# A change to a kernel

A Trainium2 kernel in raw Bass. Each change is traced through the code before it is run; then its result is given, and at the end why.

## The inputs

From the reference program:

~~~python
D_MODEL = 1024
BATCH = 1
SEQ = 512
DEPTH = 2
GRID_W = 64
CTX_LEN = 256
N_MIXERS = 2
NORM_EPS = 1e-6
MLA_HEADS = 8
QK_NOPE = 128
QK_ROPE = 64
V_DIM = 128
Q_LORA = 256
KV_LORA = 128
MLA_WIDTH = MLA_HEADS * V_DIM
MLA_IN_WIDTH = Q_LORA + KV_LORA + QK_ROPE + MLA_WIDTH
ROPE_AXIS_DIM = QK_ROPE // 2
ROPE_THETA = 10000.0
Q_BLOCK = 128
FOURIER_WIDTH = D_MODEL
FOURIER_GROUPS = 8
FOURIER_GROUP_DIM = FOURIER_WIDTH // FOURIER_GROUPS
N_MLA_LAYERS = (DEPTH + 1) // 2
N_FOURIER_LAYERS = DEPTH // 2
ADA_STD = 0.5 * D_MODEL ** -0.5
DEPTH_2 = 1
MOBA_HEADS = 8
MOBA_HEAD_DIM = 64
MOBA_BLOCK = 256
MOBA_TOPK = 3
MOBA_Q_CHUNK = 32
GLA_HEADS = 4
GLA_DK = D_MODEL // 2 // GLA_HEADS
GLA_DV = D_MODEL // GLA_HEADS
GLA_GATE_RANK = 16
GLA_GATE_TAU = 16.0
GLA_CHUNK = 64
T5_BUCKETS = 32
T5_MAX_DIST = 128
D_FF = 4 * D_MODEL
EPS = 1e-6
MOBA_WIDTH = MOBA_HEADS * MOBA_HEAD_DIM
GLA_K_WIDTH = GLA_HEADS * GLA_DK
GLA_V_WIDTH = GLA_HEADS * GLA_DV
D_IN = sum(IN_SPLIT_SIZES)
def setup_inputs(seed=0):
    out = dict(first_inputs(seed))
    for name, value in second_inputs(seed + 1).items():
        if name != "x":
            out[name + "_2"] = value
    return out
def setup_inputs(seed=0):
    import zlib
    import numpy as np
    out = dict(_drawn_inputs(seed))
    spreads = {}
    factors = {'ctx': 7.263,
     'norm_g': 8.0,
     'b_ada': 3.451,
     'mla_g_qa': 8.0,
     'mla_g_kva': 8.0,
     'moba_q_norm_g_2': 8.0,
     'moba_k_norm_g_2': 8.0,
     'gla_gate_bias_2': 4.037,
     'gla_out_norm_g_2': 3.493,
     't5_bias_2': 3.232}
    for name, (base, spread) in spreads.items():
        noise = np.random.default_rng([zlib.crc32(name.encode()), seed]).standard_normal(out[name].shape)
        drawn = base * np.exp(spread * noise) if base else spread * noise
        out[name] = jnp.asarray(drawn.astype(out[name].dtype))
    for name, factor in factors.items():
        out[name] = (out[name] * factor).astype(out[name].dtype)
    return out
~~~

## The kernel

This version passes the check below. Parts that the changes do not touch are left out, as marked.

~~~python
import math
from contextlib import ExitStack
import numpy as np
import concourse.bass as bass
from concourse import mybir
P = 128
T = 512
TC = 256
TK = T + TC
D = 1024
KC = D // P
TT = T // P
# ... lines 13 to 35 left out
A0, G1, HD, MO, FG, FZ, FO, MV, MQ, BM, GK, GG, BG, WO, FF = (
# ... lines 37 to 95 left out
def build(nc, d):
# ... lines 97 to 101 left out
    with ctx:
# ... lines 103 to 220 left out
        lo_done = sem("w_lo_done")
        tile_done = sem("tile_done")
# ... lines 223 to 277 left out
        gm_s, bm_e = sem("gate_moba"), sem("branch_moba")
# ... lines 279 to 298 left out
        def tile_no(t0, i, j, per=4):
            return t0 + j if i is None else per * i + (t0 + j)
# ... lines 301 to 312 left out
        def _(sp):
# ... lines 314 to 334 left out
            def load_tile(t0, i, j, src, k, per=4):
                if t0 or j >= 2:
                    sp.wait_ge(lo_done, tile_no(t0 - 1, i, j, per))
# ... lines 338 to 360 left out
            for r in range(6):
# ... lines 362 to 366 left out
                if r == 3:
                    sp.wait_ge(tile_done, 4)
# ... lines 369 to 372 left out
            def head_weights(i):
                for j in range(4):
                    sp.wait_ge(lo_done, tile_no(HD - 1, i, j))
# ... lines 376 to 400 left out
            with sp.Fori(0, 2) as i:
                for j in range(4):
                    load_tile(MQ, i, j, w[:, bass.ds(2 * P * i + (mw * (j // 2) + P * (j % 2)), P)], KC, 8)
                for j in range(4):
                    load_tile(MQ + 4, i, j, w[:, bass.ds(4 * P * i + (3 * mw + 2 * kw + vw + RANK + vw + P * j), P)], KC, 8)
# ... lines 406 to 438 left out
        def _(pool):
            def split_lo(t0, i, j, per=4):
                pool.wait_ge(hi_done, tile_no(t0 + 1, i, j, per))
                pool.tensor_tensor(WL[:, j, :], RAW[:, j % 2, :], f(WH[:, j, :]), ALU.subtract).then_inc(lo_done, 1)
# ... lines 443 to 486 left out
            for j in range(4):
                pool.wait_ge(v_lo, j + 1)
                split_lo(MQ, None, j)
            with pool.Fori(0, 2) as i:
                for j in range(4):
                    split_lo(MQ + 4, i, j, 8)
# ... lines 493 to 496 left out
                for j in range(4):
                    split_lo(MQ + 8, i, j, 8)
# ... lines 499 to 530 left out
        def _(act):
# ... lines 532 to 570 left out
            for j in range(4):
                act.wait_ge(tile_done, j + 1)
# ... lines 573 to 590 left out
            for r in range(8):
                act.wait_ge(tile_done, G1 + r + 1)
# ... lines 593 to 604 left out
            with act.Fori(0, 2) as i:
                def unit(j, u):
                    par = j % 2
                    if u == 5:
                        act.wait_ge(tile_done, tile_no(HD + 1, i, j))
# ... lines 610 to 625 left out
                def exps(j, q):
                    n = 16 * i + (4 * j + q)
                    act.wait_ge(s_max, n + 1)
                    act.activation(PA[:, q % 2, :], PB[:, (4 + 2 * (q % 2)) * T:(4 + 2 * (q % 2)) * T + TK], ACT.Exp, scale=MLA_SCALE,
                                   bias=NMAX[:, q % 2:q % 2 + 1], accum_out=PSUM_[:, q % 2:q % 2 + 1]).then_inc(s_exp, 1)
                def turned(j, q):
                    n = 16 * i + (4 * j + q)
                    act.wait_ge(t_mm, n + 1)
                    act.activation(PTH[:, :, q * P:(q + 1) * P], PB[:, 2 * T:2 * T + TK].rearrange("p (k n) -> p k n", n=P),
                                   ACT.Copy).then_inc(t_hi, 1)
# ... lines 636 to 646 left out
                exps(0, 0)
                exps(0, 1)
                for j in range(4):
# ... lines 650 to 657 left out
                    turned(j, 0)
                    if nxt:
                        unit(j + 1, 2)
                    exps(j, 2)
# ... lines 662 to 665 left out
                    turned(j, 1)
                    exps(j, 3)
# ... lines 668 to 671 left out
                    turned(j, 2)
                    if nxt:
                        exps(j + 1, 0)
                        if j:
                            unit(j, 5)
                    turned(j, 3)
                    if nxt:
                        exps(j + 1, 1)
# ... lines 680 to 700 left out
            with act.Fori(0, 2) as i:
                for j in range(4):
                    act.wait_ge(tile_done, tile_no(FG + 1, i, j))
                    act.activation(SG[:, 4 * i + j, :], bank(j), ACT.Silu)
                    split_hi(FG + 4, i, j)
            with act.Fori(0, 2) as i:
                def z_in(j):
                    act.wait_ge(tile_done, tile_no(FZ + 1, i, j))
# ... lines 709 to 713 left out
                    act.activation(ZH[:, j % 2, :], ZF[:, j % 2, :], ACT.Copy).then_inc(z_hi, 1)
                def a_in(j):
                    act.wait_ge(d_mm, 4 * i + (j + 1))
                    act.activation(AH[:, j % 2, :], PB[:, 4 * T:6 * T], ACT.Copy).then_inc(d_hi, 1)
                def y_in(j):
                    act.wait_ge(f_e, 4 * i + (j + 1))
                    act.activation(YH[:, 4 * i + j, :], E[:, j % 2, :], ACT.Copy).then_inc(f_hi, 1)
                z_in(0)
                z_in(1)
                a_in(0)
                z_in(2)
                a_in(1)
                y_in(0)
                z_in(3)
                a_in(2)
                y_in(1)
                a_in(3)
                y_in(2)
                y_in(3)
            fg = ROW["final_g"]
            with act.Fori(0, 2) as i:
                for j in range(4):
                    c = 4 * i + j
                    act.wait_ge(norm["h"], so_far(1, "h") + c + 1)
                    act.wait_ge(norm["acc"], so_far(1, "acc") + c + 1)
                    if j >= 2:
                        act.wait_ge(s2_acc, 4 * i + j)
                    else:
                        act.wait_ge(s2_acc, 4 * i + max(j, 1))
                    act.activation(E[:, j % 2, :], HT[:, c, :], ACT.Square, scale=COLS[:, bass.ds(4 * i + (fg + j), 1)])
                    act.activation(SQ[:, j % 2, :], HT[:, c, :], ACT.Square).then_inc(norm["sq"], 1)
                    split_hi(FO + 4, i, j)
            act.wait_ge(s2_mix, 1)
            act.activation(RS[:], RS[:], ACT.Sqrt, scale=1.0 / D, bias=DUMMY[:, 1:2]).then_inc(norm["sqrt"], 1)
            act.activation(SQ[:, 0, :], bank(4), ACT.Sqrt, scale=1.0 / D, bias=EPST[:]).then_inc(r1_sqrt, 1)
            for c in range(KC):
                act.wait_ge(norm["e"], so_far(1, "e") + c + 1)
                act.activation(UH[:, c, :], E[:, c % 2, :], ACT.Copy).then_inc(norm["hi"], 1)
            for m in range(TT):
                act.wait_ge(tile_done, MV + m + 1)
                act.activation(VH[:, m, :], bank(m), ACT.Copy).then_inc(v_hi, 1)
            for j in range(4):
                split_hi(MQ, None, j)
            with act.Fori(0, 2) as i:
                def gate(j, b):
                    act.wait_ge(tile_done, tile_no(MQ + 5, i, j, 8))
                    act.activation(MX[:, 4 * i + j, :], bank(b), ACT.Copy).then_inc(gm_s, 1)
                    split_hi(MQ + 8, i, j, 8)
                act.wait_ge(o_lo, 4 * i + HEADS)
                for j in range(4):
                    act.wait_ge(tile_done, tile_no(MQ + 1, i, j, 8))
                    if j >= 2:
                        act.wait_ge(q_ss, 4 * i + (j - 1))
                    act.activation(SQ[:, j % 2, :], bank(j), ACT.Square).then_inc(q_sq, 1)
                    split_hi(MQ + 4, i, j, 8)
                act.wait_ge(q_ss, 4 * i + 4)
                act.activation(RROW[:], bank(4), ACT.Sqrt, scale=1.0 / MD, bias=EPST[:]).then_inc(q_rt, 1)
                gate(0, 6)
                for j in range(4):
                    act.wait_ge(q_e, 4 * i + (j + 1))
                    act.activation(QKH[:, j, :], E[:, j % 2, :], ACT.Copy).then_inc(q_hi, 1)
                gate(1, 7)
                def exps(m, q):
                    act.wait_ge(s_max, 16 * i + (M0 + 4 * m + q + 1))
                    x, w = q, (q + 1) * P
                    act.activation(MP[:, m_slot(q)], MP[:, m_slot(q)], ACT.Exp, bias=MSTAT[:, x:x + 1],
                                   accum_out=MSTAT[:, 4 + x:5 + x]).then_inc(s_exp, 1)
                def turned(m, q):
                    act.wait_ge(t_mm, 16 * i + (M0 + 4 * m + q + 1))
                    act.activation(MTH[:, 0:q + 1, q * P:(q + 1) * P],
                                   bank(6 + q % 2, (q + 1) * P).rearrange("p (k n) -> p k n", n=P), ACT.Copy).then_inc(t_hi, 1)
                def output(m):
                    rows = slice(MD * (m % 2), MD * (m % 2 + 1))
                    act.wait_ge(o_mm, 4 * i + (HEADS + m + 1))
                    act.activation(YH[rows, 2 * i + m // 2, :], bank(m % 2)[rows, :], ACT.Copy).then_inc(o_hi, 1)
                exps(0, 0)
# ... lines 790 to 807 stand in the diff
                act.activation(MX[:, c, :], MX[:, c, :], ACT.Sigmoid).then_inc(gm_s, 1)
            act.wait_ge(s_low, 32)
            act.activation(LWH[:], LWR[:], ACT.Copy).then_inc(l_hi, 1)
            for j in range(4):
                act.wait_ge(tile_done, BM + j + 1)
                split_hi(GK, None, j)
                if j == 1:
                    act.wait_ge(l_mm, 1)
                    act.activation(GLO[:], bank(7)[0:RANK, :], ACT.Copy).then_inc(l_cp, 1)
            gb = ROW["gate_bias"]
            for h in range(GH):
                act.wait_ge(l_min, h + 1)
                act.activation(BT[:, h, :], bank(h), ACT.Abs, bias=COLS[:, gb + h:gb + h + 1]).then_inc(l_abs, 1)
            act.wait_ge(l_abs, GH)
            act.activation(BT[:], BT[:], ACT.Exp, scale=-1.0).then_inc(l_abs, 1)
            act.wait_ge(l_abs, GH + 1)
            act.activation(BT[:], BT[:], ACT.Ln, bias=1.0).then_inc(l_ln, 1)
            with act.Fori(0, 2) as i:
                for j in range(4):
                    act.wait_ge(tile_done, tile_no(GK + 1, i, j, 12))
                    act.activation(GQK[:, j, :], bank(j), ACT.Copy).then_inc(g_raw, 1)
                    split_hi(GK + 4, i, j, 12)
                def decays(hh):
                    n = 2 * i + hh
                    act.activation(EB[:], BT[:, n, :], ACT.Exp, scale=1.0 / TAU).then_inc(g_ex, 1)
                    act.activation(EN[:], BT[:, n, :], ACT.Exp, scale=-1.0 / TAU).then_inc(g_ex, 1)
                    act.activation(DEC[:, hh, :].unsqueeze(2), BT[:, n, :].rearrange("p (n c) -> p n c", c=CH)[:, :, CH - 1:CH],
                                   ACT.Exp, scale=1.0 / TAU).then_inc(g_ex, 1)
                def operands(hh):
                    n = 2 * i + hh
                    act.wait_ge(g_e, 4 * i + (2 * hh + 1))
                    act.activation(QDH[hh][:], E[:, 0, :], ACT.Copy).then_inc(g_hi, 1)
                    act.wait_ge(g_e, 4 * i + (2 * hh + 2))
                    if hh:
                        act.wait_ge(at_mm, n)
                    act.activation(KIH[:], E[:, 1, :], ACT.Copy).then_inc(g_hi, 1)
                    act.wait_ge(kd_d, n + 1)
                    act.activation(SQ[:, 0, :], SQ[:, 0, :], ACT.Exp, scale=1.0 / TAU).then_inc(kd_x, 1)
                def attention(hh):
                    n = 2 * i + hh
                    act.wait_ge(am_f, n + 1)
                    act.activation(AMH[:], AMF[:], ACT.Copy).then_inc(am_hi, 1)
                    act.wait_ge(kd_t, n + 1)
                    act.activation(KDH[:], bank(1).rearrange("p (k n) -> p k n", n=P), ACT.Copy).then_inc(kd_hi, 1)
                def states(hh):
                    act.wait_ge(st_f, 2 * i + (hh + 1))
                    act.activation(SH[:], SALL[:], ACT.Copy).then_inc(st_hi, 1)
                def squares(hh):
                    for x in range(2):
                        act.wait_ge(go_mm, 4 * i + (2 * hh + x + 1))
                        act.activation(SQ[:, x, :], bank(2 + x), ACT.Square).then_inc(go_sq, 1)
                def out_gate(j, b):
                    act.wait_ge(tile_done, tile_no(GK + 9, i, j, 12))
                    act.activation(SG[:, 4 * i + j, :], bank(b), ACT.Copy).then_inc(y_s, 1)
                    split_hi(GK + 12, i, j, 12)
                def root_silu(hh):
                    n = 2 * i + hh
                    act.wait_ge(go_ss, n + 1)
                    if hh:
                        act.wait_ge(y_e, 4 * i + 2)
                    act.activation(E[:, 0, :], bank(4 if hh else 1), ACT.Sqrt, scale=1.0 / DV, bias=EPST[:]).then_inc(go_rt, 1)
                    act.activation(SG[:, bass.ds(4 * i + 2 * hh, 2), :], SG[:, bass.ds(4 * i + 2 * hh, 2), :], ACT.Silu).then_inc(g_si, 1)
                act.wait_ge(b_done, GH)
                decays(0)
                operands(0)
                for hh in range(2):
                    for m in range(TT):
                        if m % 2:
                            act.wait_ge(tile_done, tile_no(GK + 4 + 2 * hh, i, m // 2 + 1, 12))
                        else:
                            act.wait_ge(gv_mm, 4 * i + (2 * hh + m // 2 + 1))
                        act.activation(GVH[:, m, hh * DV:(hh + 1) * DV], bank(4 + m, DV, DV * hh), ACT.Copy).then_inc(gv_hi, 1)
                    for j in range(2 * hh, 2 * hh + 2):
                        split_hi(GK + 8, i, j, 12)
                attention(0)
                decays(1)
                operands(1)
                out_gate(0, 2)
# ... lines 886 to 898 left out
            with act.Fori(0, 2) as i:
                for j in range(4):
                    act.wait_ge(tile_done, tile_no(GG + 1, i, j))
                    act.activation(GSIG[:, 4 * i + j, :], bank(j), ACT.Sigmoid).then_inc(gg_s, 1)
                    split_hi(GG + 4, i, j)
            with act.Fori(0, 2) as i:
                for j in range(4):
                    c = 4 * i + j
                    act.wait_ge(tile_done, tile_no(BG + 1, i, j))
# ... lines 908 to 920 left out
            def quarter(i):
                t0 = FF + 48 * (i is None)
                at8 = lambda k: 24 + k if i is None else 8 * i + k
                for b in range(8):
                    j = b % 4
                    act.wait_ge(tile_done, tile_no(t0 + (b // 4) * 4 + 1, i, j, 16))
# ... lines 927 to 933 left out
                for b in range(8 if i is not None else 4):
                    j = b % 4
                    act.wait_ge(tile_done, tile_no(t0 + 8 + (b // 4) * 4 + 1, i, j, 16))
# ... lines 937 to 944 left out
        def _(v):
# ... lines 946 to 1020 left out
            v.wait_ge(tile_done, 4)
# ... lines 1022 to 1041 left out
            with v.Fori(0, 2) as i:
# ... lines 1043 to 1064 left out
                def turned(j, q):
                    n = 16 * i + (4 * j + q)
                    v.wait_ge(t_hi, n + 1)
                    v.tensor_tensor(PTL[:, :, q * P:(q + 1) * P], PB[:, 2 * T:2 * T + TK].rearrange("p (k n) -> p k n", n=P),
                                    f(PTH[:, :, q * P:(q + 1) * P]), ALU.subtract).then_inc(t_lo, 1)
# ... lines 1070 to 1094 left out
                for j in range(4):
# ... lines 1096 to 1104 left out
                    turned(j, 0)
# ... lines 1106 to 1113 left out
                    turned(j, 1)
# ... lines 1115 to 1122 left out
                    turned(j, 2)
# ... lines 1124 to 1128 left out
                    turned(j, 3)
# ... lines 1130 to 1134 left out
            def residual(n, t0, gate):
                with v.Fori(0, 2) as i:
                    for j in range(4):
                        c = 4 * i + j
                        v.wait_ge(tile_done, tile_no(t0 + 1, i, j))
                        v.scalar_tensor_tensor(HT[:, c, :], bank(j), gate[:, bass.ds(4 * i + (16 + j), 1)], HT[:, c, :], ALU.mult, ALU.add)\
# ... lines 1141 to 1197 left out
                y_in(2)
                y_in(3)
            residual(1, FO, ADAL[1])
            fg, g1 = ROW["final_g"], ROW["norm1"]
            link(v.tensor_tensor(MULC[:], COLS[:, fg:fg + 8], COLS[:, g1:g1 + 8], ALU.mult))
            v.memset(DUMMY[:, 1:2], EPS * EPS)
            v.wait_ge(norm["ss"], so_far(1, "ss") + 1)
            v.wait_ge(s2_ss, 1)
            link(v.tensor_copy(RS[:], bank(4)))
            v.scalar_tensor_tensor(RS[:], RS[:], EPS, bank(5), ALU.mult, ALU.add).then_inc(s2_mix, 1)
            rstd(1)
            for c in range(KC + 1):
                if c < KC:
                    if c >= 2:
                        v.wait_ge(norm["lo"], so_far(1, "lo") + c - 1)
                    v.scalar_tensor_tensor(E[:, c % 2, :], HT[:, c, :], MULC[:, c:c + 1], RS[:], ALU.mult, ALU.mult).then_inc(norm["e"], 1)
                if c >= 1:
                    m = c - 1
                    v.wait_ge(norm["hi"], so_far(1, "hi") + c)
                    v.tensor_tensor(UL[:, m, :], E[:, m % 2, :], f(UH[:, m, :]), ALU.subtract).then_inc(norm["lo"], 1)
            v.wait_ge(norm["lo"], so_far(1, "lo") + KC)
            v.wait_ge(r1_sqrt, 1)
            link(v.reciprocal(SQ[:, 0, :], SQ[:, 0, :]))
            for c in range(KC):
                v.scalar_tensor_tensor(HT[:, c, :], HT[:, c, :], COLS[:, fg + c:fg + c + 1], SQ[:, 0, :], ALU.mult, ALU.mult)
            for m in range(TT):
                v.wait_ge(v_hi, m + 1)
                v.tensor_tensor(VL[:, m, :], bank(m), f(VH[:, m, :]), ALU.subtract).then_inc(v_lo, 1)
            v.wait_ge(s_bias, 16)
            with v.Fori(0, 2) as i:
                steps.loop(i, 36)
                v.wait_ge(q_rt, i + 1)
                v.reciprocal(RROW[:], RROW[:]).then_inc(q_rs, 1)
                def normed(j):
                    v.wait_ge(q_sp, 4 * i + (j + 1))
                    if j >= 2:
                        v.wait_ge(q_lo, 4 * i + (j - 1))
                    link(v.tensor_scalar(E[:, j % 2, :], bank(j), QGAIN[:] if j < 2 else COLS[:, ROW["k_norm"]:ROW["k_norm"] + 1], None,
                                         ALU.mult))
                    v.tensor_tensor(E[:, j % 2, :], bank(5 - j % 2), E[:, j % 2, :], ALU.mult).then_inc(q_e, 1)
                def low(j):
                    v.wait_ge(q_hi, 4 * i + (j + 1))
                    v.tensor_tensor(QKL[:, j, :], E[:, j % 2, :], f(QKH[:, j, :]), ALU.subtract).then_inc(q_lo, 1)
                normed(0)
                normed(1)
                low(0)
                normed(2)
                low(1)
                normed(3)
                low(2)
                low(3)
                def top(m, q):
                    x, w = q, (q + 1) * P
                    v.wait_ge(s_mm, 16 * i + (M0 + 4 * m + q + 1))
                    link(v.tensor_tensor(MP[:, m_slot(q)], bank(4 + q % 2, w), BIAS[:, 4 * i + m, T - w:T], ALU.add))
                    v.reduce_max(MSTAT[:, x:x + 1], MP[:, m_slot(q)], AX, negate=True).then_inc(s_max, 1)
                def scale(m, q):
                    x, w = q, (q + 1) * P
                    v.wait_ge(s_exp, 16 * i + (M0 + 4 * m + q + 1))
                    link(v.reciprocal(NMAX[:, x:x + 1], MSTAT[:, 4 + x:5 + x]))
                    v.tensor_scalar(MP[:, m_slot(q)], MP[:, m_slot(q)], NMAX[:, x:x + 1], None, ALU.mult).then_inc(s_scaled, 1)
                def turned(m, q):
                    v.wait_ge(t_hi, 16 * i + (M0 + 4 * m + q + 1))
                    s = slice(q * P, (q + 1) * P)
                    v.tensor_tensor(MTL[:, 0:q + 1, s], bank(6 + q % 2, (q + 1) * P).rearrange("p (k n) -> p k n", n=P),
                                    f(MTH[:, 0:q + 1, s]), ALU.subtract).then_inc(t_lo, 1)
                def output(m):
                    rows = slice(MD * (m % 2), MD * (m % 2 + 1))
                    v.wait_ge(o_hi, 4 * i + (HEADS + m + 1))
                    v.tensor_tensor(YL[rows, 2 * i + m // 2, :], bank(m % 2)[rows, :], f(YH[rows, 2 * i + m // 2, :]), ALU.subtract)\
                        .then_inc(o_lo, 1)
                top(0, 0)
                top(0, 1)
                scale(0, 0)
                for m in range(4):
# ... lines 1273 to 1283 stand in the diff
                    turned(m, 2)
                    if m < 3:
                        top(m + 1, 1)
                        scale(m + 1, 0)
                    turned(m, 3)
                output(3)
            steps.leave(2)
            v.wait_ge(l_hi, 1)
            v.tensor_tensor(LWL[:], LWR[:], f(LWH[:]), ALU.subtract).then_inc(l_lo, 1)
            for j in range(4):
                v.wait_ge(tile_done, BM + j + 1)
                v.wait_ge(gm_s, KC + 2 * j + 2)
                v.tensor_tensor(MX[:, 2 * j, :], MX[:, 2 * j, :], bank(j), ALU.mult)
                v.tensor_tensor(MX[:, 2 * j + 1, :], MX[:, 2 * j + 1, :], bank(4 + j), ALU.mult).then_inc(bm_e, 1)
            link(v.memset(RST[:], 1.0))
            link(v.memset(RST[:].rearrange("p (n c) -> p n c", c=CH)[:, :, 0:1], 0.0))
            v.memset(AMF[:], 0.0).then_inc(on_done, 1)
            gb = ROW["gate_bias"]
            for h in range(GH):
                v.wait_ge(l_up, h + 1)
                v.tensor_scalar(MN[:, h, :], bank(h), COLS[:, gb + h:gb + h + 1], 0.0, ALU.add, ALU.min).then_inc(l_min, 1)
            v.wait_ge(l_ln, 1)
            v.wait_ge(l_min, GH)
            link(v.tensor_tensor(MN[:], MN[:], BT[:], ALU.subtract))
            for h in range(GH):
                v.tensor_tensor_scan(BT[:, h, :], RST[:], MN[:, h, :], 0.0, ALU.mult, ALU.add).then_inc(b_done, 1)
            v.wait_ge(s_mask, 48)
            with v.Fori(0, 2) as i:
                steps.loop(i, 2 * 7)
                def operands(hh):
                    n = 2 * i + hh
                    v.wait_ge(g_ex, 6 * i + (3 * hh + 1))
                    v.scalar_tensor_tensor(E[:, 0, :], GQK[:, hh, :], DK ** -0.5, EB[:], ALU.mult, ALU.mult).then_inc(g_e, 1)
                    v.wait_ge(g_ex, 6 * i + (3 * hh + 2))
                    v.tensor_tensor(E[:, 1, :], GQK[:, 2 + hh, :], EN[:], ALU.mult).then_inc(g_e, 1)
                    b3 = BT[:, n, :].rearrange("p (n c) -> p n c", c=CH)
                    v.tensor_tensor(SQ[:, 0, :].rearrange("p (n c) -> p n c", c=CH), b3[:, :, CH - 1:CH].to_broadcast([P, NCH, CH]), b3,
                                    ALU.subtract).then_inc(kd_d, 1)
                    v.wait_ge(g_hi, 4 * i + (2 * hh + 1))
                    v.tensor_tensor(QDL[hh][:], E[:, 0, :], f(QDH[hh][:]), ALU.subtract).then_inc(g_lo, 1)
                    v.wait_ge(g_hi, 4 * i + (2 * hh + 2))
                    v.tensor_tensor(KIL[:], E[:, 1, :], f(KIH[:]), ALU.subtract).then_inc(g_lo, 1)
                    v.wait_ge(kd_x, n + 1)
                    v.tensor_tensor(SQ[:, 1, :], GQK[:, 2 + hh, :], SQ[:, 0, :], ALU.mult).then_inc(kd_e, 1)
                def attention(hh):
                    n = 2 * i + hh
                    v.wait_ge(at_mm, n + 1)
                    v.tensor_copy(DUMMY[:, 0:1], EPST[:])
                    v.copy_predicated(AMF[:].rearrange("p (k n) -> p k n", n=P),
                                      CMASK[:].unsqueeze(1).to_broadcast([P, TT, P]),
                                      bank(0).rearrange("p (k n) -> p k n", n=P)).then_inc(am_f, 1)
                    v.wait_ge(am_hi, n + 1)
                    v.tensor_tensor(AML[:], AMF[:], f(AMH[:]), ALU.subtract).then_inc(am_lo, 1)
                    v.wait_ge(kd_hi, n + 1)
                    v.tensor_tensor(KDL[:], bank(1).rearrange("p (k n) -> p k n", n=P), f(KDH[:]), ALU.subtract).then_inc(kd_lo, 1)
                def states(hh):
                    n = 2 * i + hh
                    v.wait_ge(kv_mm, n + 1)
                    ins = v.tensor_copy(SALL[:, 0, :], kv_bank(0))
                    for c in range(1, NCH - 1):
                        link(ins)
                        ins = v.scalar_tensor_tensor(SALL[:, c, :], SALL[:, c - 1, :], DEC[:, hh, c:c + 1], kv_bank(c), ALU.mult, ALU.add)
                    ins.then_inc(st_f, 1)
                def states_lo(hh):
                    v.wait_ge(st_hi, 2 * i + (hh + 1))
                    v.tensor_tensor(SL[:], SALL[:], f(SH[:]), ALU.subtract).then_inc(st_lo, 1)
                def normed(hh):
                    n = 2 * i + hh
                    v.wait_ge(go_rt, n + 1)
                    link(v.reciprocal(E[:, 0, :], E[:, 0, :]))
                    og = ROW["out_norm"]
                    tmp = (E[:, 1, :], E[:, 0, :])
                    for x in range(2):
                        v.scalar_tensor_tensor(tmp[x], bank(2 + x), COLS[:, og + x:og + x + 1], E[:, 0, :], ALU.mult, ALU.mult).then_inc(on_done, 1)
                    v.wait_ge(on_done, 4 * i + (2 * hh + 3))
                    v.wait_ge(g_si, n + 1)
# ... lines 1360 to 1383 left out
            with v.Fori(0, 2) as i:
                steps.loop(i, 4)
                for j in range(4):
                    c = 4 * i + j
                    v.wait_ge(tile_done, tile_no(BG + 1, i, j))
# ... lines 1389 to 1394 left out
            with v.Fori(0, 2) as i:
                for j in range(4):
                    c = 4 * i + j
                    v.wait_ge(tile_done, tile_no(WO + 1, i, j))
# ... lines 1399 to 1404 left out
            def quarter(i):
# ... lines 1406 to 1412 left out
                for b in range(8):
                    v.wait_ge(tile_done, tile_no(t0 + 8 + (b // 4) * 4 + 1, i, b % 4, 16))
# ... lines 1415 to 1424 left out
        def _(pe):
# ... lines 1426 to 1431 left out
            def product(t, j, xh, xl, n=KC, ready=None, before=0):
                pe.wait_ge(lo_done, t + 1)
# ... lines 1434 to 1437 left out
                mm.then_inc(tile_done, 1)
            def linear(t0, xh, xl, ready=None, before=0):
                with pe.Fori(0, 2) as i:
                    for j in range(4):
                        product(tile_no(t0, i, j), j, xh, xl, ready=ready if j == 0 else None, before=before)
# ... lines 1443 to 1488 left out
            for j in range(4):
                pe.wait_ge(lo_done, j + 1)
# ... lines 1491 to 1502 left out
                mm.then_inc(tile_done, 1)
# ... lines 1504 to 1524 left out
            with pe.Fori(0, 2) as i:
                def unit(j, u):
                    if u == first_units[0]:
                        pe.wait_ge(lo_done, tile_no(HD + 1, i, j))
# ... lines 1529 to 1533 left out
                    elif u == 4 and j == 0:
                        pe.wait_ge(lo_done, tile_no(HD + 3, i, 0))
# ... lines 1536 to 1552 left out
                    mm.then_inc(tile_done if u == 5 else un_mm, 1)
                def scores(j, q):
# ... lines 1555 to 1560 left out
                    for b, (k0, k1) in enumerate(((0, T), (T, TK))):
                        out = bank(4 + 2 * par + b, k1 - k0)
                        three(out, QNH[:, j % 2, s], QNL[:, j % 2, s], KNH[j % 2][:, k0:k1], KNL[j % 2][:, k0:k1], True, False)
                        mm = three(out, QPH[:, j % 2, s], QPL[:, j % 2, s], KPH[:, k0:k1], KPL[:, k0:k1], False, True)
# ... lines 1565 to 1611 left out
                    if nxt:
                        scores(j + 1, 1)
                        if j:
                            unit(j, 5)
                    else:
                        output(3, 0, 2)
                    turn(j, 3)
                output(3, 2, 3)
                output(3, 3, 4)
            linear(MO, UH, UL, ready=o_lo)
            def sums(n, b):
                pe.wait_ge(norm["acc"], so_far(n, "acc") + KC + 2)
                pe.matmul(bank(b), ONES[:], ACC[:], start=True, stop=True).then_inc(norm["ss"], 1)
            sums(0, 4)
            linear(FG, UH, UL, ready=norm["lo"], before=so_far(0, "lo"))
            for r in range(6, 8):
                modulation(r)
            pe.wait_ge(s_mask, 32)
            pe.wait_ge(df_lo, 2)
            with pe.Fori(0, 2) as i:
                def dims(j):
                    pe.wait_ge(z_lo, 4 * i + (j + 1))
                    if j >= 1:
                        pe.wait_ge(d_lo, 4 * i + j)
                    for q in range(4):
                        s = slice(q * P, (q + 1) * P)
                        mm = three(bank(4, 2 * GROUP, 2 * GROUP * q), ZH[:, j % 2, s], ZL[:, j % 2, s], CDH[:], CDL[:], True, True)
                    mm.then_inc(d_mm, 1)
                def toks(j):
                    pe.wait_ge(d_lo, 4 * i + (j + 1))
                    if j >= 2:
                        pe.wait_ge(f_e, 4 * i + (j - 1))
                    for odd in range(2):
                        for k in range(4):
                            q, sine = 2 * odd + k // 2, k % 2
                            s = slice(2 * GROUP * q + GROUP * sine, 2 * GROUP * q + GROUP * (sine + 1))
                            mat = 2 * (2 * odd + sine) + k // 2
                            mm = three(bank(6 + j % 2, HALF, HALF * odd), AH[:, j % 2, s], AL[:, j % 2, s],
                                       DFH[:, mat, :], DFL[:, mat, :], k == 0, k == 3)
                    mm.then_inc(f_mm, 1)
                def lin(j):
                    product(tile_no(FZ, i, j), j, UH, UL)
                lin(0)
                lin(1)
                dims(0)
                lin(2)
                dims(1)
                toks(0)
                lin(3)
                dims(2)
                toks(1)
                dims(3)
                toks(2)
                toks(3)
            linear(FO, YH, YL, ready=f_lo)
            sums(1, 4)
            pe.wait_ge(s2_acc, KC + 1)
            pe.matmul(bank(5), ONES[:], ACC2[:], start=True, stop=True).then_inc(s2_ss, 1)
            def rows_product(t0, m, b, ready=None, before=0):
                s = slice(m * P, (m + 1) * P)
                out = bank(b).rearrange("p (a n) -> p a n", n=P)
                for k in range(KC):
                    if ready is not None:
                        pe.wait_ge(ready, before + k + 1)
                    mm = three(out, UH[:, k, s], UL[:, k, s], WH[:, :, k * P:(k + 1) * P], WL[:, :, k * P:(k + 1) * P],
                               k == 0, k == KC - 1)
                mm.then_inc(tile_done, 1)
            pe.wait_ge(lo_done, MV + 4)
            for m in range(TT):
                rows_product(MV, m, m, ready=norm["lo"] if m == 0 else None, before=so_far(1, "lo"))
            with pe.Fori(0, 2) as i:
                def ss(j):
                    pe.wait_ge(q_sq, 4 * i + (j + 1))
                    pe.matmul(bank(4), HPICK[:, 96 - 32 * j:224 - 32 * j], SQ[:, j % 2, :], start=j == 0, stop=j == 3).then_inc(q_ss, 1)
                def spread(j):
                    if j >= 2:
# ... lines 1688 to 1698 stand in the diff
                    if j:
                        ss(j - 1)
                ss(3)
                gate(0, 6)
                pe.wait_ge(q_rs, i + 1)
                for j in range(4):
                    spread(j)
                gate(1, 7)
                def scores(m, q):
                    n, w = 16 * i + (M0 + 4 * m + q), (q + 1) * P
                    if m == 0 and q == 0:
                        pe.wait_ge(q_lo, 4 * i + 4)
                    if m or q >= 2:
                        pe.wait_ge(s_max, n - 1)
                    rows = slice(MD * (m % 2), MD * (m % 2 + 1))
                    s = slice(q * P, (q + 1) * P)
                    three(bank(4 + q % 2, w), QKH[rows, m // 2, s], QKL[rows, m // 2, s],
                          QKH[rows, 2 + m // 2, 0:w], QKL[rows, 2 + m // 2, 0:w], True, True).then_inc(s_mm, 1)
                def turn(m, q):
                    n = 16 * i + (M0 + 4 * m + q)
                    pe.wait_ge(s_scaled, n + 1)
                    if m or q >= 2:
                        pe.wait_ge(t_lo, n - 1)
                    for k in range(q + 1):
                        mm = pe.transpose(bank(6 + q % 2, P, k * P), MP[:, m_slot(q)][:, k * P:(k + 1) * P], IDENT[:])
                    mm.then_inc(t_mm, 1)
                def output(m):
                    pe.wait_ge(t_lo, 16 * i + (M0 + 4 * m + 4))
                    if m == 0:
                        pe.wait_ge(vs_done, 4 * i + 4)
                    for k in range(TT):
                        mm = three(bank(m % 2, T - k * P, k * P), VSH[:, m // 2, k, :], VSL[:, m // 2, k, :],
                                   MTH[:, k, k * P:T], MTL[:, k, k * P:T], k == 0, k == TT - 1)
                    mm.then_inc(o_mm, 1)
                scores(0, 0)
                scores(0, 1)
                for m in range(4):
                    scores(m, 2)
                    scores(m, 3)
                    if m:
                        output(m - 1)
                    turn(m, 0)
# ... lines 1741 to 1752 stand in the diff
                for o in range(2):
                    for k in range(4):
                        s = slice(2 * P * k + P * o, 2 * P * k + P * (o + 1))
                        mm = three(bank(4 * o + j), WH[:, j, s], WL[:, j, s], YH[:, k, :], YL[:, k, :], k == 0, k == 3)
                mm.then_inc(tile_done, 1)
            pe.wait_ge(o_lo, HEADS + MH)
            branch(0)
            branch(1)
            pe.wait_ge(l_lo, 1)
            for k in range(KC):
                mm = three(bank(7), LWH[:, k, :], LWL[:, k, :], UH[:, k, :], UL[:, k, :], k == 0, k == KC - 1)
            mm.then_inc(l_mm, 1)
            branch(2)
            pe.wait_ge(s_low, 32)
            pe.wait_ge(l_cp, 1)
            branch(3)
            for h in range(GH):
                pe.wait_ge(bm_e, h + 1)
                pe.matmul(bank(h), GUP[:, h * DK:(h + 1) * DK], GLO[:], start=True, stop=True).then_inc(l_up, 1)
            pe.wait_ge(l_abs, GH)
            with pe.Fori(0, 2) as i:
                def attention(hh):
                    n = 2 * i + hh
                    if hh == 0:
                        pe.wait_ge(g_lo, 4 * i + 2)
                    pe.wait_ge(kd_e, n + 1)
                    for k in range(TT):
                        mm = pe.transpose(bank(1, P, k * P), SQ[:, 1, k * P:(k + 1) * P], IDENT[:])
                    mm.then_inc(kd_t, 1)
                    if hh:
                        pe.wait_ge(y_s, 4 * i + 2)
                    for k in range(TT):
                        s = slice(k * P, (k + 1) * P)
                        mm = three(bank(0, P, k * P), KIH[:, s], KIL[:, s], QDH[hh][:, s], QDL[hh][:, s], True, True)
                    mm.then_inc(at_mm, 1)
                def kv(hh):
                    pe.wait_ge(kd_lo, 2 * i + (hh + 1))
                    if hh == 0:
                        pe.wait_ge(gv_lo, 8 * i + 8)
                    for c in range(NCH - 1):
                        rows = slice(CH * (c % 2), CH * (c % 2 + 1))
                        vals = slice(hh * DV, (hh + 1) * DV)
                        mm = three(kv_bank(c), KDH[rows, c // 2, :], KDL[rows, c // 2, :],
                                   GVH[rows, c // 2, vals], GVL[rows, c // 2, vals], True, True)
                    mm.then_inc(kv_mm, 1)
                def inside(hh):
                    n = 2 * i + hh
                    pe.wait_ge(am_lo, n + 1)
                    if hh:
                        pe.wait_ge(on_done, 4 * i + 3)
                    else:
                        pe.wait_ge(y_s, 4 * i + 1)
                    for x in range(2):
                        for k in range(TT):
                            vals = slice(hh * DV + x * P, hh * DV + (x + 1) * P)
                            s = slice(k * P, (k + 1) * P)
                            three(bank(2 + x, P, k * P), GVH[:, k, vals], GVL[:, k, vals], AMH[:, s], AML[:, s], k == 0, False)
                def across(hh):
                    pe.wait_ge(st_lo, 2 * i + (hh + 1))
                    for x in range(2):
                        for c in range(1, NCH):
                            s, vals = slice(c * CH, (c + 1) * CH), slice(x * P, (x + 1) * P)
                            mm = three(bank(2 + x, CH, c * CH), SH[:, c - 1, vals], SL[:, c - 1, vals], QDH[hh][:, s], QDL[hh][:, s],
                                       False, c == NCH - 1)
                        mm.then_inc(go_mm, 1)
                def sums_out(hh):
                    for x in range(2):
                        pe.wait_ge(go_sq, 4 * i + (2 * hh + x + 1))
                        mm = pe.matmul(bank(4 if hh else 1), ONES[:], SQ[:, x, :], start=x == 0, stop=x == 1)
                    mm.then_inc(go_ss, 1)
                def out_gate(j, b):
                    pe.wait_ge(lo_done, tile_no(GK + 9, i, j, 12))
                    if j == 3:
                        pe.wait_ge(y_s, 4 * i + 3)
                    for k in range(KC):
                        mm = three(bank(b), wsl(WH, j, k), wsl(WL, j, k), UH[:, k, :], UL[:, k, :], k == 0, k == KC - 1)
                    mm.then_inc(tile_done, 1)
                for j in range(4):
                    if j == 2:
                        pe.wait_ge(on_done, 4 * i + 1)
                    product(tile_no(GK, i, j, 12), j, UH, UL)
                for hh in range(2):
                    pe.wait_ge(lo_done, tile_no(GK + 6 + 2 * hh, i, 0, 12))
                    for m in range(TT):
# ... lines 1837 to 1843 left out
                        mm.then_inc(tile_done if m % 2 else gv_mm, 1)
# ... lines 1845 to 1858 left out
            with pe.Fori(0, 2) as i:
                for j in range(4):
                    if j == 2:
                        pe.wait_ge(on_done, 2 * GH + 1)
                    product(tile_no(GG, i, j), j, UH, UL)
# ... lines 1864 to 1868 left out
            def quarter(i):
                t0 = FF + 48 * (i is None)
                for b in range(2, 8):
                    product(tile_no(t0 + (b // 4) * 4, i, b % 4, 16), b % 4, YH, YL)
                for b in range(8):
                    product(tile_no(t0 + 8 + (b // 4) * 4, i, b % 4, 16), b % 4, UH, UL, ready=f_ylo if b == 0 else None,
                            before=24 if i is None else 8 * i)
                if i is not None:
                    for b in range(2):
                        product(tile_no(t0 + 16, i, b, 16), b, YH, YL)
# ... lines 1879 to 1918 left out
~~~

## The check

Each version is built for the chip and then run in the instruction-level simulator with its race detector on. The run must end, and the outputs must be finite and agree with the reference within bounds. A version can fail by a data race, a semaphore race, a deadlock, NaN or inf, wrong values, a read of memory that it has not written, or a refusal by the build. The simulator fills memory that was never written with NaN and refuses most reads of bytes that still belong to an earlier tile.

## Change 1, to the kernel above

~~~diff
--- before.py
+++ after.py
@@ -790,18 +790,18 @@
                 exps(0, 1)
                 for m in range(4):
                     exps(m, 2)
-                    exps(m, 3)
                     if m:
                         output(m - 1)
                     turned(m, 0)
                     turned(m, 1)
+                    exps(m, 3)
                     if m < 3:
                         exps(m + 1, 0)
                     turned(m, 2)
                     if m < 3:
                         exps(m + 1, 1)
                     turned(m, 3)
-                    if m % 2 == 0:
+                    if m % 2:
                         gate(2 + m // 2, 2 + m // 2)
                 output(3)
             for c in range(KC):
@@ -1273,11 +1273,11 @@
                     top(m, 2)
                     scale(m, 1)
                     top(m, 3)
+                    turned(m, 0)
                     scale(m, 2)
+                    turned(m, 1)
                     if m:
                         output(m - 1)
-                    turned(m, 0)
-                    turned(m, 1)
                     if m < 3:
                         top(m + 1, 0)
                     scale(m, 3)
@@ -1688,11 +1688,13 @@
                         pe.wait_ge(q_e, 4 * i + (j - 1))
                     rows = slice(32 * j, 32 * (j + 1))
                     pe.matmul(bank(5 - j % 2), HSPREAD[rows, :], RROW[rows, :], start=True, stop=True).then_inc(q_sp, 1)
-                def gate(j, b):
-                    pe.wait_ge(lo_done, tile_no(MQ + 5, i, j, 8))
-                    for k in range(KC):
+                def gate(j, b, k0=0, k1=KC):
+                    if k0 == 0:
+                        pe.wait_ge(lo_done, tile_no(MQ + 5, i, j, 8))
+                    for k in range(k0, k1):
                         mm = three(bank(b), wsl(WH, j, k), wsl(WL, j, k), UH[:, k, :], UL[:, k, :], k == 0, k == KC - 1)
-                    mm.then_inc(tile_done, 1)
+                    if k1 == KC:
+                        mm.then_inc(tile_done, 1)
                 pe.wait_ge(o_lo, 4 * i + HEADS)
                 for j in range(4):
                     product(tile_no(MQ, i, j, 8), j, UH, UL)
@@ -1741,12 +1743,11 @@
                     turn(m, 1)
                     if m < 3:
                         scores(m + 1, 0)
+                    gate(2 + m // 2, 2 + m // 2, (m % 2) * KC // 2, (m % 2 + 1) * KC // 2)
                     turn(m, 2)
                     if m < 3:
                         scores(m + 1, 1)
                     turn(m, 3)
-                    if m % 2 == 0:
-                        gate(2 + m // 2, 2 + m // 2)
                 output(3)
             def branch(j):
                 pe.wait_ge(lo_done, BM + j + 1)
~~~

### Trace

1. The diff, hunk by hunk.
   - ACT: `exps(m, 3)` moves behind `turned(m, 0)` and `turned(m, 1)`. `gate` moves from `m % 2 == 0` to odd m (s_exp, t_hi, gm_s, banks 2 and 3).
   - DVE: `turned(m, 0)` moves ahead of `scale(m, 2)`, `turned(m, 1)` behind it, and both ahead of `output(m-1)` (t_lo, s_scaled, o_lo).
   - PE definition: `gate` takes `k0, k1`, waits only at k0 == 0 and increments only at k1 == KC.
   - PE loop: half a gate runs each m, after `scores(m+1, 0)` and before `turn(m, 2)`, instead of a whole gate at the end of even m.

2. Gate arithmetic, with KC = 8. `(m % 2) * KC // 2` gives 0, 4, 0, 4, and `(m % 2 + 1) * KC // 2` gives 4, 8, 4, 8. So m=0 runs gate(2, 2, 0, 4), m=1 gate(2, 2, 4, 8), m=2 gate(3, 3, 0, 4) and m=3 gate(3, 3, 4, 8). Start is set at k=0 only and the last stop at k=7. `tile_done` rises once per gate, at m=1 and m=3. ACT's gates call j=2 at m=1 and j=3 at m=3, so the arguments agree.

3. Does the open group in bank 2 or 3 survive the interleaving? Between the halves of gate(2) PE runs turn(0, 2) in bank 6, scores(1, 1) in bank 5, turn(0, 3) in 7, scores(1, 2) and (1, 3) in 4 and 5, output(0) in bank 0, turns (1, 0) and (1, 1) in 6 and 7, and scores(2, 0) in 4. For gate(3), output(2) again uses bank 0. The Trainium skill's PSUM page states that a first-matmul flag clears bits only in its own 2 KiB bank, so nothing there clears bits in bank 2 or 3.

4. Are banks 2 and 3 free when the first half starts? Their earlier content is the q/k products, read by ACT's Square and by DVE's `normed(2)` and `normed(3)`. DVE's `low(3)` comes after those, and PE passed `pe.wait_ge(q_lo, 4 * i + 4)` in scores(0, 0). ACT's Squares feed q_sq, which `ss` needs earlier. The old contents are consumed.

5. Is WH slot j kept between halves? ACT overwrites WH[:, j] by `split_hi(MQ + 8, i, j, 8)` only after `act.wait_ge(tile_done, tile_no(MQ + 5, i, j, 8))`, which the second half raises. Pool's split_lo waits hi_done. The second half needs no new lo_done wait, as it reads the same tile on the same engine.

6. Is tile order kept? Within one i, the products take four tiles and gates 0, 1, 2, 3 follow in order. No other `tile_done` increment lies between, so gate(2) lands at MQ + 7 + 8i, what ACT waits for.

7. Next trip's use of bank 3: could product(3) of i=1 overwrite it before ACT's gate(3) copy? `product` waits on lo_done of tile MQ + 8 + 3. That needs split_hi of that tile, which follows the copy on ACT's strict FIFO. PE's `o_lo` wait also covers ACT's output(3), which comes after the gate. After i=1 `branch(j)` waits `lo_done, BM + j + 1`, on the same following tile. The reuse is ordered.

8. Deadlock, first trip, writing counts relative to 16i + M0.
   - PE scores(0, 2) needs s_max 1, and scores(0, 3) s_max 2; the leading tops give both.
   - DVE: top(0, 2), scale(0, 1) with s_exp 2, top(0, 3), then turned(0, 0) with t_hi 1.
   - ACT: exps(0, 2) with s_max 3, then turned(0, 0) with t_mm 1. PE turn(0, 0) needs only s_scaled 1, from the leading scale(0, 0).
   - DVE scale(0, 2) needs s_exp 3, already issued. DVE turned(0, 1) needs t_hi 2, hence t_mm 2 and s_scaled 2 from scale(0, 1).
   - ACT exps(0, 3) needs s_max 4, already sent ahead of DVE's turned(0, 0).
   - PE scores(1, 0) needs s_max 3. Half gate(2) needs lo_done for MQ + 7, whose split_hi ran in the q loop.
   - PE turn(0, 2): s_scaled 3 and t_lo 1. DVE top(1, 0): s_mm 5. DVE scale(0, 3): s_exp 4, which ACT sends before it waits for s_max 5. No cycle here.

9. Middle trip, m=1. PE output(0) needs t_lo 4 and vs_done. DVE's turned(0, 3) ended m=0, and its t_hi came from ACT's turned(0, 3). The lines that raise vs_done are left out, but neither this wait nor its place changed. ACT output(0) follows exps(1, 2); DVE's top(1, 2) for it comes first. DVE turned(1, 0) now stands before output(0): it needs t_hi 5, which ACT sends after output(0), which needs only PE's o_mm. ACT does not need DVE's output(0) there. PE turn(1, 0) needs s_scaled 5 and t_lo 3. ACT's gate(2) at the end needs PE's half before turn(1, 2), already behind ACT's turned(1, 3).

10. Last trip, m=3. ACT: exps(3, 2), output(2), turned 0 and 1, exps(3, 3), turned 2 and 3, gate(3), output(3). PE: the gate half, turn(3, 2), turn(3, 3), output(3). DVE: scale(3, 3), turned(3, 2), turned(3, 3), output(3). Each dependency points to an earlier item, so the trip ends.

11. Is the later ACT gate a source of load deadlock? Its split_hi waits for loads of MQ + 10; `load_tile` needs lo_done of MQ + 8, from gate(0)'s earlier split and Pool. Four Pool lines before that are left out and unchanged. The new place is after PE's vs_done-dependent output(0), which only relaxes the order.

12. MP and statistics reuse. top(m+1, 0) overwrites MP slot 0 after DVE turned(m, 0), which follows t_hi and hence turn(m, 0). top(m+1, 1) follows turned(m, 1); top(m+1, 2) and (m+1, 3) follow turned(m, 3). `m_slot` itself is unseen, but four tops already precede any `turned` on DVE, and its callers keep these orders.

13. MTH and MTL: does the earlier turned(m, 0) overwrite what output(m-1) reads? ACT waits t_mm for turn(m, 0), which PE issues after output(m-1). The TensorE page says matmuls complete in program order. DVE waits t_hi behind that. Transpose banks 6 and 7 remain guarded by `pe.wait_ge(t_lo, n - 1)`.

14. Output banks: the later DVE output(m-1) must precede PE output(m+1) in the same bank. That output waits t_lo 4(m+1)+4, raised by turned(m+1, 3), after output(m-1) in DVE order. For m=1: output(0) precedes turned(2, 3), so bank 0 is safe for output(2).

15. Counters: s_exp, s_scaled, t_hi, t_lo and o_lo each still rise in q order within their engine, so every wait names the same event. The `link` count for `steps.loop(i, 36)` is unchanged. Operands are the same kinds on the same engines.

16. Weighing: no fault found. The riskiest access is the half-open gate group in bank 2 with WH[:, 2], closed by ACT's tile_done wait before both the copy and the split. The forecast is a pass, the unseen Pool lines being the residual doubt.

Verdict before the run: it passes the check (chance of passing: 91 in 100).

### Result

The version failed with a data race.

~~~text
RaceCondition: Single-core race (core 0)
READ(mixed_58) without proper synchronization with prior op WRITE(mixed_58) which is Activation instruction #448, but this READ is only synchronized with Activation instructions through #447.
Prior Instruction I-2729 : ACT Activation out=[dt.float32@mixed_58_set:R[Activation_tmp_2727][[4096, 128], [1, 512]]] in=[dt.float32@psum_set+1536:[[4096, 128], [1, 512]], 0, 1, 0] func=ActivationFunctionType.Copy  update:S[gate_moba]++1
[cut]
~~~

## Trying a fix

The unsynchronized write is Activation #448, a Copy from psum offset 1536, which is bank 3, into `mixed_58`, raising `gate_moba`: gate(3, 3) of the last trip, writing MX[:, 7, :]. The reader's line is cut; the Sigmoid over MX[:, c, :] is the likely one. After the change ACT runs turned(3, 3), gate(3, 3), output(3). The o_mm wait in output(3) reaches back through PE's t_lo wait and DVE's t_hi wait only to turned(3, 3), #447. At m == 2 the copy preceded that chain; `if m % 2:` put it behind. The Sigmoid loop has no wait of its own. A repair must wait for the copy's completion: gate raises gm_s four times a trip, KC in all. Waiting once before the loop keeps the moved gate.

~~~diff
--- before.py
+++ after.py
@@ -805,4 +805,5 @@
                         gate(2 + m // 2, 2 + m // 2)
                 output(3)
+            act.wait_ge(gm_s, KC)
             for c in range(KC):
                 act.activation(MX[:, c, :], MX[:, c, :], ACT.Sigmoid).then_inc(gm_s, 1)
~~~

The two trips raise gm_s exactly eight times, all ahead of the new wait in ACT's program, so it can be met and covers #448. Every Sigmoid increment is ordered after the wait, and DVE's thresholds from KC + 2 keep their meaning. Reuse of bank 3 is still ordered through split_hi and lo_done. A second fault may lie in code after this point, which the failed run did not reach, but the printed waits show none. Chance of passing: 93 in 100.

The patched version passed the check.

The pass confirms that one completion wait orders the last gate copy ahead of the sigmoids, and no second fault showed; the patched version was not run on a chip. The patch cures the fault and keeps every moved line. It adds slightly more order than needed: all eight sigmoids wait, though only c=7 reads that copy. A wait for `KC + 7` just before that sigmoid would also do.

## Why change 1 failed

What decides is that program order on ACT does not order a write before a read; the check's message shows it, and the Bass notes say same-engine waits are often required. Before the change `exps(3, 3)` followed the copy and raised s_exp; `scale(3, 3)`, `turn(3, 3)` and the t_mm wait in `turned(3, 3)` carried it back. Chip harm is unclear: the Trainium skill's stale reads concern adjacent instructions, and here `output(3)` and seven sigmoids stand between the copy and its reader.

The trace in hindsight. No step visited the readers of MX. Step 1 listed the moved gate with "s_exp, t_hi, gm_s, banks 2 and 3" and left out its destination, so later steps traced, for the gate, only the bank, WH, the counters and deadlock. Step 16 called the risky access "closed by ACT's tile_done wait before both the copy and the split"; that wait orders PE before the copy, not the copy before the sigmoid.

Step 11's "which only relaxes the order" is an answer about load deadlock alone; the same move took away the copy's path through `exps(3, 3)`. Step 15's "every wait names the same event" may hold for the listed counters but does not show that every needed wait exists: nothing on ACT waited on gm_s between the copy and the sigmoids.

The printed `ACT.Sigmoid` loop directly after `output(3)`, with no wait of its own, showed it. The question to ask was which ACT instruction the o_mm wait proves complete.

To carry over. When an instruction moves later on its engine, find every later reader of its output, the same engine's included, and follow the waits before that reader back to the newest instruction they prove complete. If that falls short of the moved write, and no drain of its engine stands between, the read is not ordered behind it and needs a wait or, on the same engine, an explicit drain.
